# A change to a kernel

A Trainium2 kernel in raw Bass. Each change is traced through the code before it is run; then its result is given, and at the end why.

## The inputs

From the reference program:

~~~python
D_MODEL = 1024
BATCH = 1
SEQ = 512
DEPTH = 2
CHUNK = 64
Q_BLOCK = 128
N_MIXERS = 3
D_FF = 2816
EPS = 1e-6
A_HEADS = 8
A_KV_HEADS = 2
A_GROUP = A_HEADS // A_KV_HEADS
A_HEAD_DIM = 128
IDX_HEADS = 8
IDX_DIM = 64
TOPK_MAX = 256
A_SIZES = (A_HEADS * A_HEAD_DIM, A_KV_HEADS * A_HEAD_DIM, A_KV_HEADS * A_HEAD_DIM, IDX_HEADS * IDX_DIM, IDX_DIM, IDX_HEADS)
B_HEADS = 8
B_HEAD_DIM = 128
B_SIZES = (B_HEADS * B_HEAD_DIM, B_HEADS * B_HEAD_DIM, B_HEADS * B_HEAD_DIM, B_HEADS, B_HEADS * B_HEAD_DIM)
C_HEADS = 4
C_KEY_DIM = D_MODEL // 2
C_VAL_DIM = D_MODEL
C_HK = C_KEY_DIM // C_HEADS
C_HV = C_VAL_DIM // C_HEADS
C_GATE_RANK = 16
C_GATE_TAU = 16.0
C_SIZES = (C_KEY_DIM, C_KEY_DIM, C_VAL_DIM, C_VAL_DIM, C_GATE_RANK)
N_A = len(range(0, DEPTH, N_MIXERS))
N_B = len(range(1, DEPTH, N_MIXERS))
N_C = len(range(2, DEPTH, N_MIXERS))
kernel_name = "hybrid_dsa_fox_gla_macaron_adaln"
_drawn_inputs = setup_inputs
def setup_inputs(seed: int = 0) -> dict:
    key = jax.random.key(seed)
    ks = jax.random.split(key, 24)
    nrm = lambda k, shape, s: jax.random.normal(k, shape, jnp.float32) * s
    D = D_MODEL
    return {
        "x": nrm(ks[0], (BATCH, SEQ, D), 1.0),
        "c": nrm(ks[1], (BATCH, D), 1.0),
        "mod_w": nrm(ks[2], (DEPTH, D, 9 * D), 0.5 * D ** -0.5),
        "mod_b": nrm(ks[3], (DEPTH, 9 * D), 0.02),
        "ffn1_w_gu": nrm(ks[4], (DEPTH, D, 2 * D_FF), D ** -0.5),
        "ffn1_w_down": nrm(ks[5], (DEPTH, D_FF, D), D_FF ** -0.5),
        "ffn2_w_gu": nrm(ks[6], (DEPTH, D, 2 * D_FF), D ** -0.5),
        "ffn2_w_down": nrm(ks[7], (DEPTH, D_FF, D), D_FF ** -0.5),
        "post_gain": 1.0 + nrm(ks[8], (DEPTH, D), 0.02),
        "dsa_w_in": nrm(ks[9], (N_A, D, sum(A_SIZES)), D ** -0.5),
        "dsa_q_gain": 1.0 + nrm(ks[10], (N_A, A_HEAD_DIM), 0.02),
        "dsa_k_gain": 1.0 + nrm(ks[11], (N_A, A_HEAD_DIM), 0.02),
        "dsa_w_out": nrm(ks[12], (N_A, A_HEADS * A_HEAD_DIM, D), (A_HEADS * A_HEAD_DIM) ** -0.5),
        "fox_w_in": nrm(ks[13], (N_B, D, sum(B_SIZES)), D ** -0.5),
        "fox_f_bias": jax.random.uniform(ks[14], (N_B, B_HEADS), jnp.float32, 1.0, 4.0),
        "fox_q_gain": 1.0 + nrm(ks[15], (N_B, B_HEAD_DIM), 0.02),
        "fox_k_gain": 1.0 + nrm(ks[16], (N_B, B_HEAD_DIM), 0.02),
        "fox_w_out": nrm(ks[17], (N_B, B_HEADS * B_HEAD_DIM, D), (B_HEADS * B_HEAD_DIM) ** -0.5),
        "gla_w_in": nrm(ks[18], (N_C, D, sum(C_SIZES)), D ** -0.5),
        "gla_w_gate_up": nrm(ks[19], (N_C, C_GATE_RANK, C_KEY_DIM), C_GATE_RANK ** -0.5),
        "gla_b_gate": nrm(ks[20], (N_C, C_KEY_DIM), 0.1),
        "gla_o_gain": 1.0 + nrm(ks[21], (N_C, C_HV), 0.02),
        "gla_w_out": nrm(ks[22], (N_C, C_VAL_DIM, D), C_VAL_DIM ** -0.5),
    }
def setup_inputs(seed=0):
    import zlib
    import numpy as np
    out = dict(_drawn_inputs(seed))
    spreads = {}
    factors = {'dsa_q_gain': 8.0, 'dsa_k_gain': 8.0, 'fox_q_gain': 21.596, 'fox_k_gain': 8.0}
    for name, (base, spread) in spreads.items():
        noise = np.random.default_rng([zlib.crc32(name.encode()), seed]).standard_normal(out[name].shape)
        drawn = base * np.exp(spread * noise) if base else spread * noise
        out[name] = __import__('jax').numpy.asarray(drawn.astype(out[name].dtype))
    for name, factor in factors.items():
        out[name] = (out[name] * factor).astype(out[name].dtype)
    return out
~~~

## The kernel

This version passes the check below. Parts that the changes do not touch are left out, as marked.

~~~python
from contextlib import ExitStack
import concourse.bass as bass
from concourse import mybir
from concourse.alu_op_type import AluOpType as ALU
F32 = mybir.dt.float32
F32R = mybir.dt.float32r
BF16 = mybir.dt.bfloat16
ACT = mybir.ActivationFunctionType
P = 128
D = 1024
SEQ = 512
KT = D // P
NB = SEQ // P
# ... lines 14 to 17 left out
HEADS = 8
# ... lines 19 to 21 left out
IDX_HEADS = 8
IDX_DIM = 64
# ... lines 24 to 37 left out
BOFF = [0, 128, 384, 768]
KEYS = 1280
TOFF = [0, 512, 896, 1152]
# ... lines 41 to 57 left out
    first = FFN_TILES[f] + per_third * t + 2 * pair
    return range(first, first + 2)
def down_tiles(f, t, d):
    if f >= 2 or t == 2:
# ... lines 62 to 67 stand in the diff
        def sb(name, shape, dt=F32):
            return ctx.enter_context(nc.sbuf_tensor(name, shape, dt))
        def sem(name):
            return ctx.enter_context(nc.semaphore(name))
# ... lines 72 to 74 left out
        xT = sb("xT", [P, KT, SEQ])
        h_hi = sb("h_hi", [P, KT, SEQ], F32R)
        h_lo = sb("h_lo", [P, KT, SEQ], F32R)
        hid_hi = sb("hid_hi", [P, KT, SEQ], F32R)
        hid_lo = sb("hid_lo", [P, KT, SEQ], F32R)
        mod_tile = sb("mod_tile", [P, D])
        cond = sb("cond", [P, D])
        act_tmp = sb("act_tmp", [P, 2, SEQ])
        dve_tmp = sb("dve_tmp", [P, 2, SEQ])
        sq = sb("sq", [P, 2, SEQ])
        ssum = sb("ssum", [P, SEQ])
        ident = sb("ident", [P, P])
# ... lines 87 to 102 left out
        rowsum = sb("rowsum", [P, 4, NB])
        rowinv = sb("rowinv", [P, 4, NB])
        iw = sb("iw", [P, NB * 8])
        top8 = sb("top8", [P, 8])
        qk = sb("qk", [P, 4, SEQ], F32R)
        pt_hi = sb("pt_hi", [P, KEYS], F32R)
        pt_lo = sb("pt_lo", [P, KEYS], F32R)
# ... lines 110 to 113 left out
        def piece(at, n):
            return arena[:, at:at + n]
        mod_slot = [piece(D * n, D) for n in range(6)] + [mod_tile[:, :], act_tmp.rearrange("p a n -> p (a n)")]
        ring_slot = [mod_tile[:, :]] + [piece(n * D, D) for n in (2, 3, 4)]
        def tile_slot(t):
            return mod_slot[t % MOD_SLOTS] if t < MOD_FIRST else ring_slot[t % MOD_RING]
        gains = cols[:, GAIN_AT:GAIN_AT + 2 * KT]
        f_bias = cols[0:HEADS, HEAD_AT + 4:HEAD_AT + 5]
        def head_gain(n):
# ... lines 123 to 129 stand in the diff
        dsa_vT = piece(1280, 2 * SEQ).rearrange("p (t n) -> p t n", t=2)
        dsa_S = [piece(KEYS * (1 + n), KEYS) for n in range(4)]
        gain_sum, gain_sq = piece(0, SEQ), piece(SEQ, 2 * SEQ).rearrange("p (t n) -> p t n", t=2)
        fox_qk = piece(0, 2 * SEQ).rearrange("p (t n) -> p t n", t=2)
        fox_vT = piece(1024, SEQ)
        fox_sig = piece(1536, 2 * SEQ).rearrange("p (t n) -> p t n", t=2)
        fox_nb = piece(2560, 2 * SEQ).rearrange("p (t n) -> p t n", t=2)
        fox_S = [piece(3584, KEYS), piece(4864, KEYS)]
        cum = piece(4864, SEQ)
        cum_hi, cum_lo = hid_hi[0:HEADS, KT - 1, :], hid_lo[0:HEADS, KT - 1, :]
        low = [ctx.enter_context(nc.psum_tensor(f"bank{i}", [P, SEQ], F32)) for i in range(4)]
        middle = ctx.enter_context(nc.psum_tensor("bank45", [P, 2, SEQ], F32))
        high = [ctx.enter_context(nc.psum_tensor(f"bank{i}", [P, SEQ], F32)) for i in (6, 7)]
        bank = [b[:, :] for b in low] + [middle[:, n, :] for n in range(2)] + [b[:, :] for b in high]
# ... lines 144 to 149 stand in the diff
        c_in, cols_in, const_ready, bf_ready, one_added = (
            sem("c_in"), sem("cols_in"), sem("const_ready"), sem("bf_ready"), sem("one_added"))
        silu_ready, cond_spread, cond_kept, first_added = (
            sem("silu_ready"), sem("cond_spread"), sem("cond_kept"), sem("first_added"))
        first_in = [sem(f"first_in{s}") for s in range(MOD_SLOTS)]
        ring_in = [sem(f"ring_in{s}") for s in range(MOD_RING)]
        mod_done, h_full = sem("mod_done"), sem("h_full")
        sq_ready, ssum_added, stat_done = sem("sq_ready"), sem("ssum_added"), sem("stat_done")
        var_ready, rstd_ready, root_ready, rb_ready = sem("var_ready"), sem("rstd_ready"), sem("root_ready"), sem("rb_ready")
        normed, h_rounded, h_ready = sem("normed"), sem("h_rounded"), sem("h_ready")
        act_out, hid_rounded, hid_ready = sem("act_out"), sem("hid_rounded"), sem("hid_ready")
# ... lines 161 to 166 stand in the diff
        v_turned, v_rounded, v_ready = sem("v_turned"), sem("v_rounded"), sem("v_ready")
        q_rounded, q_split, qk_normed, qk_rounded = sem("q_rounded"), sem("q_split"), sem("qk_normed"), sem("qk_rounded")
        s_done, masked, negmax_ready, exp_done, p_ready = (
            sem("s_done"), sem("masked"), sem("negmax_ready"), sem("exp_done"), sem("p_ready"))
        p_turned, pt_rounded, pt_ready = sem("p_turned"), sem("pt_rounded"), sem("pt_ready")
        inverted, pv_done, gated = sem("inverted"), sem("pv_done"), sem("gated")
        fz_ready, ls_ready, cum_ready = sem("fz_ready"), sem("ls_ready"), sem("cum_ready")
        nb_done, nb_ready = sem("nb_done"), sem("nb_ready")
        gsq_ready, gsum_added = sem("gsq_ready"), sem("gsum_added")
        stored = sem("stored")
        block = ctx.enter_context(nc.Block())
        @block.sync
        def _(sp):
# ... lines 180 to 199 left out
            for f in range(4):
                for t, (f0, k) in enumerate(THIRDS):
# ... lines 202 to 217 left out
        def _(pool):
            pool.memset(ident[:, :], 0.0).then_inc(const_ready, 1)
# ... lines 220 to 230 left out
            def job(j, n, at=0):
                pool.wait_ge(var_ready, j + 1)
                pool.tensor_tensor(rstd[:, j % 2, at:at + n], var[:, j % 2, at:at + n], minus_half[:, 0:n], ALU.pow)\
                    .then_inc(rstd_ready, 1)
            job(0, 4)
            def first_lo(s):
                pool.wait_ge(hi_ready, s + 1)
                pool.wait_ge(lo_ready, s)
                pool.tensor_tensor(wlo[:, s, :, :], wraw[:, s, :, :], whi[:, s, :, :].bitcast(F32), ALU.subtract)\
                    .then_inc(lo_ready, 1)
            for k in range(KT):
# ... lines 242 to 245 left out
                pool.tensor_tensor(h_lo[:, k, :], sq[:, k % 2, :], h_hi[:, k, :].bitcast(F32), ALU.subtract)\
# ... lines 247 to 253 left out
            def lo(n):
                pool.wait_ge(hi_ready, n + 1)
                pool.wait_ge(lo_ready, n)
                pool.tensor_tensor(wlo[:, n % RING, :, :], wraw[:, n % RING, :, :],
                                   whi[:, n % RING, :, :].bitcast(F32), ALU.subtract).then_inc(lo_ready, 1)
            lo(DSA_BASE + 10)
            lo(DSA_BASE + 11)
            job(2, 8)
            for j in range(HEADS):
                if j == HEADS - 1:
                    job(3, NB * EARLY)
                pool.wait_ge(q_rounded, j + 1)
                pool.tensor_tensor(hid_lo[:, j, :], act_tmp[:, j % 2, :], hid_hi[:, j, :].bitcast(F32), ALU.subtract)\
# ... lines 267 to 282 stand in the diff
            for t in range(FFN_TILES[2], FFN_TILES[3]):
                fetch(t)
            job(8, 4)
# ... lines 286 to 297 left out
        def _(act):
            def hi(s, i=0):
# ... lines 300 to 304 left out
                act.activation(whi[:, s % RING, :, :], wraw[:, s % RING, :, :], ACT.Copy).then_inc(hi_ready, 1)
# ... lines 306 to 324 left out
            def first_h(k):
# ... lines 326 to 331 left out
                act.activation(h_hi[:, k, :], sq[:, k % 2, :], ACT.Copy).then_inc(h_rounded, 1)
            def ffn(f, st):
                for t, (f0, k) in enumerate(THIRDS):
                    up, down = third_units(f, t)
                    def up_body(up, i, h0):
                        for q in range(2):
# ... lines 338 to 345 left out
                            act.activation(hid_hi[:, bass.ds(i * 2 + h0 + q, 1), :], dve_tmp[:, q:q + 1, :], ACT.Copy)\
                                .then_inc(hid_rounded, 1)
# ... lines 348 to 372 left out
            def exps(J, S, b):
                act.wait_ge(negmax_ready, J + 1)
                slot = J % len(S)
                sb_ = S[slot][:, BOFF[b]:BOFF[b] + (b + 1) * P]
# ... lines 377 to 384 stand in the diff
            act.dma_start(cond[0:1, :], cvec[0:1, :]).then_inc(c_in, 16)
            act.dma_start(cols[:, :], columns[:, :]).then_inc(cols_in, 16)
            act.wait_ge(c_in, 16)
# ... lines 388 to 398 left out
            act.activation(cond[:, :], cond_wide, ACT.Copy).then_inc(cond_kept, 1)
# ... lines 400 to 402 left out
            def iq_unit(n, count):
                act.wait_ge(unit_done, U + n + 2)
                act.activation(hid_hi[:, n, :], bank[(U + n + 1) % 2], ACT.Copy).then_inc(iq_rounded, 1)
                for m in range(count):
                    hi(U + 4 + n + m + (1 if n else 0))
            def relus(g):
# ... lines 409 to 417 stand in the diff
                act.activation(sq[:, g, :], bank[n % 2], ACT.Square).then_inc(qk_sq, 1)
                act.wait_ge(evicted, n)
                act.activation(dsa_k[:, g, :], bank[n % 2], ACT.Copy, scale=kgain[:, 0:1]).then_inc(evicted, 1)
                hi(n + 4)
            def dsa_v_unit(g, n):
                act.wait_ge(unit_done, n + 1)
                act.wait_ge(evicted, n)
                act.activation(dsa_vT[:, g, :], bank[n % 2][:, :], ACT.Copy).then_inc(evicted, 1)
                hi(n + 4)
            iq_unit(0, 2)
            iq_unit(1, 1)
# ... lines 429 to 442 stand in the diff
                    for g in range(KV_HEADS):
                        act.wait_ge(qk_normed, g + 1)
                        act.activation(qk[:, g, :], dsa_k[:, g, :], ACT.Copy).then_inc(qk_rounded, 1)
# ... lines 446 to 451 left out
                act.activation(act_tmp[:, j % 2, :], bank[n % 2][:, :], ACT.Copy, scale=head_gain(0))\
                    .then_inc(evicted, 1)
                act.wait_ge(evicted, n + 1)
                act.activation(hid_hi[:, j, :], act_tmp[:, j % 2, :], ACT.Copy).then_inc(q_rounded, 1)
                hi(n + 4)
            dsa_v_unit(1, U + 16)
# ... lines 458 to 472 stand in the diff
            round_h(3, 1, 0)
            ffn(2, 5)
            round_h(4, 1, 1)
# ... lines 476 to 483 left out
            def fox_units(j):
# ... lines 485 to 492 left out
                act.activation(fox_nb[:, j % 2, :], bank[OB][:, :], ACT.Copy).then_inc(nb_ready, 1)
                act.wait_ge(unit_done, n + 3)
                act.wait_ge(evicted, n + 2)
                act.activation(fox_vT, bank[n % 2][:, :], ACT.Copy).then_inc(evicted, 1)
                for q in range(2):
                    act.wait_ge(qk_normed, 3 + 2 * j + q)
                    act.activation(qk[:, q, :], fox_qk[:, q, :], ACT.Copy).then_inc(qk_rounded, 1)
                act.wait_ge(v_turned, 3 + j)
                act.activation(v_hi[:, j % 2, :, :], bank[VB][:, :], ACT.Copy).then_inc(v_rounded, 1)
# ... lines 502 to 507 left out
            for j in range(HEADS + 1):
                J = HEADS + j
# ... lines 510 to 517 left out
                if j:
                    act.wait_ge(gated, j)
                    act.activation(hid_hi[:, j - 1, :], dve_tmp[:, 1, :], ACT.Copy).then_inc(hid_rounded, 1)
# ... lines 521 to 526 left out
        def _(dve):
            links = [0]
            def link(ins):
                links[0] += 1
                ins.then_inc(linked, 1)
                dve.wait_ge(linked, links[0])
            def lo(s, i=0):
                if s >= UNITS:
                    return
                dve.wait_ge(hi_ready, s + 1 + RING * i)
                dve.tensor_tensor(wlo[:, s % RING, :, :], wraw[:, s % RING, :, :], whi[:, s % RING, :, :].bitcast(F32),
                                  ALU.subtract).then_inc(lo_ready, 1)
# ... lines 539 to 556 left out
            def split_roots(j, n):
                dve.wait_ge(rstd_ready, j + 1)
                link(dve.tensor_copy(root[:, j % 2, 0, 0:n], rstd[:, j % 2, 0:n]))
                dve.tensor_tensor(root[:, j % 2, 1, 0:n], rstd[:, j % 2, 0:n], root[:, j % 2, 0, 0:n].bitcast(F32),
                                  ALU.subtract).then_inc(root_ready, 1)
# ... lines 562 to 586 left out
            def norm(v, st, layer, which, fused=False):
# ... lines 588 to 602 left out
                for k in range(KT):
                    if k >= 2:
                        dve.wait_ge(h_ready, KT * v + k - 1)
                    dve.scalar_tensor_tensor(out=dve_tmp[:, k % 2, :], in0=xT[:, k, :], scalar=column[:, k:k + 1],
                                             in1=bank[RB][:, :], op0=ALU.mult, op1=ALU.mult).then_inc(normed, 1)
# ... lines 608 to 614 left out
            def add_x(s, d, i, g):
                dve.wait_ge(unit_done, s + 1 + 4 * i)
                dve.scalar_tensor_tensor(out=xT[:, bass.ds(i * 4 + d, 1), :], in0=bank[s % 4][:, :].unsqueeze(1),
                                         scalar=g[:, bass.ds(i * 4 + d, 1)], in1=xT[:, bass.ds(i * 4 + d, 1), :],
                                         op0=ALU.mult, op1=ALU.add).then_inc(evicted, 1)
            def down_stats(down, st, g):
                for d in range(KT):
# ... lines 622 to 629 left out
                    if d:
                        lo(down + d + 3)
            def ffn(f, st):
                for t, (f0, k) in enumerate(THIRDS):
                    up, down = third_units(f, t)
                    tile0 = HID_BASE[("ffn", f)] + f0
                    pair0 = PAIR_BASE[f] + f0
                    for n in range(k):
                        s, q = up + 2 * n, n % 2
                        dve.wait_ge(act_out, pair0 + n + 1)
                        dve.tensor_tensor(dve_tmp[:, q, :], act_tmp[:, q, :], bank[(s + 1) % 4][:, :], ALU.mult)\
                            .then_inc(evicted, 2)
                        lo(s + 4)
                        lo(s + 5)
                        dve.wait_ge(hid_rounded, tile0 + n + 1)
                        dve.tensor_tensor(hid_lo[:, n, :], dve_tmp[:, q, :], hid_hi[:, n, :].bitcast(F32),
                                          ALU.subtract).then_inc(hid_ready, 1)
# ... lines 647 to 650 left out
                    if t < 2:
                        for d in range(KT):
                            add_x(down + d, d, 0, gate)
                            lo(down + d + 4)
# ... lines 655 to 658 left out
            def post(st, layer):
                spread_rstd(st)
                for d in range(KT):
                    at = KT * layer + d
                    dve.scalar_tensor_tensor(out=xT[:, d, :], in0=xT[:, d, :], scalar=gains[:, at:at + 1],
                                             in1=bank[RB][:, :], op0=ALU.mult, op1=ALU.mult).then_inc(posted, 1)
# ... lines 665 to 673 stand in the diff
                slot = J % len(S)
                dve.wait_ge(masked, NB * (J + 1))
                dve.tensor_scalar(negmax[:, slot, :], rowmax[:, slot, :], -1.0, None, ALU.mult)\
                    .then_inc(negmax_ready, 1)
            def invert_sums(J, S):
                slot = J % len(S)
                dve.wait_ge(exp_done, NB * (J + 1))
                link(dve.reciprocal(rowinv[:, slot, :], rowsum[:, slot, :]))
            def normalise(J, S, b):
                slot = J % len(S)
# ... lines 684 to 690 stand in the diff
            def split_v(slot, src, n):
                dve.wait_ge(v_rounded, n)
                dve.tensor_tensor(v_lo[:, slot, :, :], src[:, :].rearrange("p (b n) -> p b n", b=NB),
                                  v_hi[:, slot, :, :].bitcast(F32), ALU.subtract).then_inc(v_ready, 1)
            dve.wait_ge(const_ready, 6)
            dve.tensor_copy(ident_r[:, :], ident[:, :])
            dve.tensor_copy(ident_b[:, :], ident[:, :]).then_inc(bf_ready, 1)
# ... lines 698 to 700 left out
            dve.tensor_scalar(kgain[:, 0:1], head_gain(1), float(HD) ** 0.5, None, ALU.mult)
            dve.tensor_scalar(kgain[:, 1:2], head_gain(3), float(HD) ** 0.5, None, ALU.mult).then_inc(one_added, 1)
# ... lines 703 to 712 left out
            def first_norm(k):
# ... lines 714 to 716 left out
                dve.scalar_tensor_tensor(out=dve_tmp[:, k % 2, :], in0=xT[:, k, :], scalar=modc[:, KT + k:KT + k + 1],
                                         in1=bank[RB][:, :], op0=ALU.mult, op1=ALU.mult).then_inc(normed, 1)
            first_norm(0)
            lo(0)
            lo(1)
# ... lines 722 to 729 left out
            def iq_unit(n):
                dve.wait_ge(iq_rounded, n + 1)
                dve.tensor_tensor(hid_lo[:, n, :], bank[(U + n + 1) % 2], hid_hi[:, n, :].bitcast(F32), ALU.subtract)\
                    .then_inc(evicted, 1)
            def index_sums(g):
                for m in range(6 * g, 6 * g + 6):
                    b, head = m % 3 + 1, m // 3
                    w, at = (b + 1) * P, 8 * b + head
# ... lines 738 to 747 stand in the diff
            dve.tensor_copy(ikx[0:72, :], bank[U % 2][0:72, :]).then_inc(evicted, 1)
            iq_unit(0)
            lo(U + 4)
# ... lines 751 to 771 stand in the diff
            link(dve.memset(mask[0:CHUNK, P - CHUNK:P], MASKED))
            def top_k(b, r0, r1):
                w = (b + 1) * P
                sc = mask[:, BOFF[b]:BOFF[b] + w]
                if r0 == 0:
                    link(dve.memset(mask[0:CHUNK, BOFF[b] + w - CHUNK:BOFF[b] + w], OUTSIDE))
                for r in range(r0, r1):
                    link(dve.max(top8[:, :], sc))
                    link(dve.match_replace(out=sc, in_to_replace=top8[:, :], in_values=sc, imm_value=TAKEN))
                if r1 == TOPK // 8:
                    link(dve.tensor_scalar(sc, sc, (TAKEN + OUTSIDE) / 2, MASKED, ALU.is_gt, ALU.mult))
            top_k(1, 0, 13)
            dve.wait_ge(qk_stat, 1)
            dve.tensor_scalar(var[:, 0, 0:8], bank[STAT][:, 0:8], 1.0, HD * EPS, ALU.mult, ALU.add)\
# ... lines 786 to 789 left out
            for g in range(KV_HEADS):
                dve.wait_ge(k_rb, g + 1)
                dve.tensor_tensor(dsa_k[:, g, :], dsa_k[:, g, :], bank[K_BANK[g]][:, :], ALU.mult)\
                    .then_inc(qk_normed, 1)
            top_k(2, 4, 7)
            for g in range(KV_HEADS):
                dve.wait_ge(qk_rounded, g + 1)
                dve.tensor_tensor(qk[:, 2 + g, :], dsa_k[:, g, :], qk[:, g, :].bitcast(F32), ALU.subtract)\
                    .then_inc(k_ready, 1)
# ... lines 799 to 801 left out
            dve.tensor_scalar(var[:, 1, 0:NB * EARLY], bank[STAT][:, 0:NB * EARLY], 1.0, HD * EPS, ALU.mult,
                              ALU.add).then_inc(var_ready, 1)
            top_k(3, 10, 16)
            dve.wait_ge(qk_stat, 1 + HEADS)
# ... lines 806 to 828 stand in the diff
                        split_v(g, bank[T_BANK[g]], g + 1)
# ... lines 830 to 839 stand in the diff
            ffn(1, 3)
            norm(3, 3, 1, 0, fused=True)
            for d in range(KT):
                dve.scalar_tensor_tensor(out=xT[:, d, :], in0=xT[:, d, :], scalar=gains[:, d:d + 1],
                                         in1=bank[POST_RB][:, :], op0=ALU.mult, op1=ALU.mult).then_inc(posted, 1)
# ... lines 845 to 853 left out
            dve.scalar_tensor_tensor(out=z_small, in0=z, scalar=-1.0, in1=z, op0=ALU.mult, op1=ALU.min)\
                .then_inc(fz_ready, 1)
            lo(U + 4)
            dve.wait_ge(ls_ready, 2)
            link(dve.scalar_tensor_tensor(out=z, in0=z, scalar=0.0, in1=z_small, op0=ALU.min, op1=ALU.subtract))
            link(dve.tensor_tensor_scan(cum[0:HEADS, :], sq[0:HEADS, 0, :], z, 0.0, ALU.mult, ALU.subtract))
            link(dve.tensor_copy(cum_hi, cum[0:HEADS, :]))
            dve.tensor_tensor(cum_lo, cum[0:HEADS, :], cum_hi.bitcast(F32), ALU.subtract).then_inc(cum_ready, 1)
            def fox_units(j):
                n = U + 1 + 4 * j
                for q, g in enumerate((head_gain(2), kgain[:, 1:2])):
                    dve.wait_ge(qk_sq, 11 + 2 * j + q)
                    if j:
                        dve.wait_ge(k_ready, 2 + 2 * j)
                    dve.tensor_scalar(fox_qk[:, q, :], bank[(n + q) % 2][:, :], g, None, ALU.mult).then_inc(evicted, 1)
                    lo(n + q + 4)
                dve.wait_ge(qk_stat, 10 + j)
                dve.tensor_scalar(var[:, (9 + j) % 2, 0:8], bank[STAT][:, 0:8], 1.0, HD * EPS, ALU.mult, ALU.add)\
# ... lines 872 to 877 left out
                for q in range(2):
                    dve.wait_ge(qk_rounded, 3 + 2 * j + q)
                    dve.tensor_tensor(qk[:, 2 + q, :], fox_qk[:, q, :], qk[:, q, :].bitcast(F32), ALU.subtract)\
                        .then_inc(k_ready, 1)
# ... lines 882 to 886 left out
            for j in range(HEADS + 1):
                J = HEADS + j
# ... lines 889 to 899 left out
                if j:
                    dve.wait_ge(pv_done, J)
                    dve.wait_ge(hid_ready, HID_BASE["fox"] + j - 1)
                    dve.tensor_tensor(dve_tmp[:, 1, :], bank[OB][:, :], fox_sig[:, (j - 1) % 2, :], ALU.mult)\
                        .then_inc(gated, 1)
                    dve.wait_ge(hid_rounded, HID_BASE["fox"] + j)
                    dve.tensor_tensor(hid_lo[:, j - 1, :], dve_tmp[:, 1, :], hid_hi[:, j - 1, :].bitcast(F32),
                                      ALU.subtract).then_inc(hid_ready, 1)
# ... lines 908 to 921 left out
        def _(pe):
# ... lines 923 to 931 left out
            def unit(s, i, dst, K, A_hi, A_lo, free, ready=None):
# ... lines 933 to 935 left out
                for k in range(K):
                    if ready is not None:
                        pe.wait_ge(hid_rounded, ready + k + 1)
                    with_hi(dst, s, k, A_hi[:, k, :], k == 0)
                    if ready is not None:
                        pe.wait_ge(hid_ready, ready + k + 1)
                    ins = with_lo(dst, s, k, A_lo[:, k, :], k == K - 1)
                ins.then_inc(unit_done, 1)
            def pair(s, i, banks, free, v=None):
# ... lines 945 to 947 left out
                for k in range(KT):
# ... lines 949 to 954 left out
                    for q in range(2):
                        ins = with_lo(bank[banks[q]][:, :], s + q, k, h_lo[:, k, :], k == KT - 1)
                ins.then_inc(unit_done, 2)
            def spread(dst, j, at):
                for b in range(NB):
                    for part in range(2):
                        column = root[:, j % 2, part, at + b:at + b + 1].broadcast_to([P, P])
                        ins = pe.matmul(dst[:, b * P:(b + 1) * P], column, ident_r[:, :], start=(part == 0),
                                        stop=(part == 1))
                return ins
            def stat(st):
# ... lines 966 to 981 left out
                for b in range(NB):
                    ins = pe.matmul(bank[OB][:, b:b + 1], sq[:, 1, b * P:(b + 1) * P], ones[:, 0:1], start=False,
                                    stop=True, skip_group_check=True)
                ins.then_inc(stat_done, 1)
# ... lines 986 to 993 left out
            def ffn(f, v):
                for t, (f0, k) in enumerate(THIRDS):
# ... lines 996 to 1010 left out
                    tile0 = HID_BASE[("ffn", f)] + f0
                    def down_body(i, q0, n):
                        for q in range(q0, n):
                            s = down + q
                            unit(s, i, bank[s % 4][:, :], k, hid_hi, hid_lo, s - 3, tile0 if q == 0 else None)
                    if t < 2:
                        with pe.Fori(0, 2) as i:
                            down_body(i, 0, 4)
                    else:
                        down_body(0, 0, KT)
# ... lines 1021 to 1034 stand in the diff
                        ins = pe.matmul(bank[OB][:, t * P:SEQ], V[:, v, t, :], PT[:, cols_], start=(t == n == 0),
                                        stop=(t == NB - 1 and n == 2))
                ins.then_inc(pv_done, 1)
            def score(dst, q_hi, q_lo, k_hi, k_lo, last):
                pe.matmul(dst, q_hi, k_hi, start=True, stop=False)
                pe.matmul(dst, q_hi, k_lo, start=False, stop=False)
                return pe.matmul(dst, q_lo, k_hi, start=False, stop=last)
            def first_stat():
                pe.wait_ge(const_ready, 6)
                pe.wait_ge(silu_ready, 1)
                for n in range(2):
                    ins = pe.matmul(bank[4 + n], ones[0:1, :], cond[0:1, n * SEQ:(n + 1) * SEQ], start=True, stop=True)
                ins.then_inc(cond_spread, 1)
                pe.wait_ge(first_added, KT - 1)
                for b in range(NB):
                    ins = pe.matmul(bank[OB][:, b:b + 1], ssum[:, b * P:(b + 1) * P], ones[:, 0:1], start=(b == 0),
                                    stop=True, skip_group_check=True)
                ins.then_inc(stat_done, 1)
                pe.wait_ge(root_ready, 1)
                spread(bank[RB], 0, 0).then_inc(rb_ready, 1)
            def first_units():
                def part(q0, k):
# ... lines 1057 to 1061 left out
                    for q in (q0, q0 + 1):
                        ins = with_lo(bank[q][:, :], q, k, h_lo[:, k, :], k == KT - 1)
                    return ins
# ... lines 1065 to 1075 left out
            pair(U, 0, (U % 2, (U + 1) % 2), U, 1)
            def plain(n):
                unit(U + n, 0, bank[(U + n) % 2], KT, h_hi, h_lo, U + n - 1)
            def dots(g):
# ... lines 1080 to 1104 stand in the diff
                for b in range(NB):
                    ins = pe.matmul(bank[STAT][:, NB * g + b:NB * g + b + 1], sq[:, g, b * P:(b + 1) * P],
                                    ones[:, 0:1], start=True, stop=True)
            ins.then_inc(qk_stat, 1)
            def dsa_q_stat(j):
# ... lines 1110 to 1114 left out
                for b in range(NB):
                    ins = pe.matmul(bank[STAT][:, NB * j + b:NB * j + b + 1], sq[:, j % 2, b * P:(b + 1) * P],
                                    ones[:, 0:1], start=True, stop=True)
                ins.then_inc(qk_stat, 1)
# ... lines 1119 to 1129 left out
            pe.wait_ge(evicted, U + 17)
            for g in range(KV_HEADS):
                for b in range(NB):
                    ins = pe.transpose(bank[T_BANK[g]][:, b * P:(b + 1) * P], dsa_vT[:, g, b * P:(b + 1) * P],
# ... lines 1134 to 1146 stand in the diff
                    if kind == 0 and j >= lag:
                        turn_of(b)
                    if kind == 1 and j < HEADS:
                        score_of(b)
# ... lines 1151 to 1163 stand in the diff
            stat(2)
            ffn(1, 2)
            stat(3)
# ... lines 1167 to 1170 left out
            def fox_units(j):
# ... lines 1172 to 1179 left out
                head = ident_r[0:HEADS, j:j + 1].broadcast_to([HEADS, P])
                pe.matmul(bank[OB][:, :], head, cum_hi, start=True, stop=False)
                pe.matmul(bank[OB][:, :], head, cum_lo, start=False, stop=True).then_inc(nb_done, 1)
                pe.wait_ge(qk_sq, 12 + 2 * j)
                for q in range(2):
                    for b in range(NB):
                        ins = pe.matmul(bank[STAT][:, NB * q + b:NB * q + b + 1], act_tmp[:, q, b * P:(b + 1) * P],
                                        ones[:, 0:1], start=True, stop=True)
                ins.then_inc(qk_stat, 1)
# ... lines 1189 to 1193 left out
                if j:
                    pe.wait_ge(masked, NB * (HEADS + j))
                for b in range(NB):
                    ins = pe.transpose(bank[VB][:, b * P:(b + 1) * P], fox_vT[:, b * P:(b + 1) * P], ident[:, :])
                ins.then_inc(v_turned, 1)
                unit(n + 3, 0, bank[(n + 1) % 2][:, :], KT, h_hi, h_lo, n + 2)
            def fox_score(j, b):
                if b == 0:
                    pe.wait_ge(k_ready, 4 + 2 * j)
                    pe.wait_ge(v_ready, 3 + j)
                pe.wait_ge(masked, NB * (HEADS + j) + b - 1)
# ... lines 1205 to 1210 left out
            for j in range(HEADS + 1):
                J = HEADS + j
                def pv_of():
                    pe.wait_ge(nb_ready, min(j + 1, HEADS))
                    if j >= 2:
                        pe.wait_ge(gated, j - 1)
                    pv(J - 1, (j - 1) % 2)
# ... lines 1218 to 1230 left out
HID_BASE = {("ffn", 0): 0, "dsa": 22, ("ffn", 1): 30, ("ffn", 2): 52, "fox": 74, ("ffn", 3): 82}
PAIR_BASE = [0, 22, 44, 66]
def _units(np, i):
# ... lines 1234 to 1246 left out
    dsa = [tiles(w, 2048)] + [tiles(w, 1536 + P * j) for j in range(4)]
# ... lines 1248 to 1284 left out
~~~

## The check

Each version is built for the chip and then run in the instruction-level simulator with its race detector on. The run must end, and the outputs must be finite and agree with the reference within bounds. A version can fail by a data race, a semaphore race, a deadlock, NaN or inf, wrong values, a read of memory that it has not written, or a refusal by the build. The simulator fills memory that was never written with NaN and refuses most reads of bytes that still belong to an earlier tile.

## Change 1, to the kernel above

~~~diff
--- before.py
+++ after.py
@@ -62,6 +62,8 @@
         return range(0)
     first = FFN_TILES[f] + 24 * t + 16 + d
     return range(first, first + 1)
+def turned_before(J):
+    return 3 * min(J, HEADS) + NB * max(J - HEADS, 0)
 def build(nc, xt, cvec, columns, mod_t, w_units, out):
     ctx = ExitStack()
     with ctx:
@@ -123,7 +125,7 @@
             return cols[:, HEAD_AT + n:HEAD_AT + n + 1]
         mask = piece(0, KEYS)
         ik_hi, ik_lo = hid_hi[:, 4, :], hid_lo[:, 4, :]
-        relu = piece(3328, 2 * SEQ).rearrange("p (t n) -> p t n", t=2)
+        relu = piece(2304, 4 * SEQ).rearrange("p (t n) -> p t n", t=4)
         ikx = piece(4352, SEQ)
         ikd = piece(4864, SEQ)
         dsa_k = piece(5376, 2 * SEQ).rearrange("p (t n) -> p t n", t=2)
@@ -144,6 +146,9 @@
         cond_wide = middle.rearrange("p a n -> p (a n)")
         S_BANK, T_BANK, KV_BANK, STAT, RB, MODB, OB, VB = (4, 5), (6, 2), (2, 3), 3, 6, 5, 7, 4
         K_BANK = (2, 6)
+        DOT_BANK = (2, 3, 4, 5, 6, 7)
+        DSA_S_BANK = (4, 5, 0, 1)
+        TURNS = [(0, 1, 6), (1, 2, 2), (2, 4, 3)]
         raw_in = [sem(f"raw_in{s}") for s in range(RING)]
         hi_ready, lo_ready, unit_done, evicted = sem("hi_ready"), sem("lo_ready"), sem("unit_done"), sem("evicted")
         x_in = [sem(f"x_in{k}") for k in range(KT)]
@@ -161,6 +166,7 @@
         posted = sem("posted")
         linked = sem("linked")
         iq_rounded, ik_rounded, ik_split = sem("iq_rounded"), sem("ik_rounded"), sem("ik_split")
+        iw_ready = sem("iw_ready")
         ik_spread, iw_turned, dots_done, relu_ready, relu_used = (
             sem("ik_spread"), sem("iw_turned"), sem("dots_done"), sem("relu_ready"), sem("relu_used"))
         qk_sq, qk_stat, k_rb, k_ready = sem("qk_sq"), sem("qk_stat"), sem("k_rb"), sem("k_ready")
@@ -267,16 +273,17 @@
                     .then_inc(q_split, 1)
                 lo(DSA_BASE + 12 + j)
             job(4, NB * (HEADS - EARLY), NB * EARLY)
-            for j in range(HEADS):
+            for j in range(1, HEADS):
                 slot = j % len(dsa_S)
                 pool.wait_ge(inverted, j + 1)
+                pool.wait_ge(p_ready, NB)
                 for b in range(NB):
                     sb_ = dsa_S[slot][:, BOFF[b]:BOFF[b] + (b + 1) * P]
                     pool.tensor_scalar(sb_, sb_, rowinv[:, slot, b:b + 1], None, ALU.mult).then_inc(p_ready, 1)
             job(5, 4)
             for t in range(FFN_TILES[1], FFN_TILES[2]):
                 if t == FFN_TILES[1]:
-                    pool.wait_ge(p_turned, NB * HEADS)
+                    pool.wait_ge(p_turned, turned_before(HEADS))
                 fetch(t)
             job(6, 4)
             job(7, 4)
@@ -377,8 +384,8 @@
                 act.activation(sb_, sb_, ACT.Exp, bias=negmax[:, slot, b:b + 1], scale=1.0,
                                accum_out=rowsum[:, slot, b:b + 1]).then_inc(exp_done, 1)
             def round_pt(J, t):
-                act.wait_ge(p_turned, NB * J + t + 1)
-                if J and t == 0:
+                act.wait_ge(p_turned, turned_before(J) + t + 1)
+                if t == 0:
                     act.wait_ge(pv_done, J)
                 act.activation(pt_hi[:, TOFF[t]:TOFF[t] + (NB - t) * P],
                                bank[T_BANK[t % 2]][:, 0:(NB - t) * P], ACT.Copy).then_inc(pt_rounded, 1)
@@ -409,9 +416,9 @@
                 for m in range(6 * g, 6 * g + 6):
                     w = (m % 3 + 2) * P
                     act.wait_ge(dots_done, m + 1)
-                    if m >= 2:
-                        act.wait_ge(relu_used, m - 1)
-                    act.activation(relu[:, m % 2, 0:w], bank[S_BANK[m % 2]][:, 0:w], ACT.Relu).then_inc(relu_ready, 1)
+                    if m >= 4:
+                        act.wait_ge(relu_used, m - 3)
+                    act.activation(relu[:, m % 4, 0:w], bank[DOT_BANK[m % 6]][:, 0:w], ACT.Relu).then_inc(relu_ready, 1)
             def dsa_k_unit(g):
                 n = U + 5 + g
                 act.wait_ge(unit_done, n + 1)
@@ -429,14 +436,14 @@
             act.wait_ge(ik_spread, 32)
             for r, src in ((0, ikx), (64, ikd)):
                 act.activation(ik_hi[r:r + 64, :], src[r:r + 64, :], ACT.Copy).then_inc(ik_rounded, 1)
+            iq_unit(2, 1)
             relus(0)
-            iq_unit(2, 1)
+            iq_unit(3, 1)
             relus(1)
-            iq_unit(3, 1)
+            dsa_k_unit(0)
             relus(2)
-            dsa_k_unit(0)
+            dsa_k_unit(1)
             relus(3)
-            dsa_k_unit(1)
             dsa_v_unit(0, U + 7)
             for j in range(HEADS):
                 if j == 2:
@@ -458,15 +465,19 @@
             for g in range(KV_HEADS):
                 act.wait_ge(v_turned, g + 1)
                 act.activation(v_hi[:, g, :, :], bank[T_BANK[g]][:, :], ACT.Copy).then_inc(v_rounded, 1)
-            for j in range(HEADS + 3):
-                for b in range(NB):
-                    if j >= 3:
-                        round_pt(j - 3, b)
-                    if 1 <= j <= HEADS:
+            for j in range(HEADS + 4):
+                if 3 <= j < HEADS + 3:
+                    for g, (t0, t1, at) in enumerate(TURNS):
+                        w = TOFF[t1] - TOFF[t0] if t1 < NB else KEYS - TOFF[t0]
+                        act.wait_ge(p_turned, 3 * (j - 3) + g + 1)
+                        act.activation(pt_hi[:, TOFF[t0]:TOFF[t0] + w], bank[at][:, 0:w], ACT.Copy)\
+                            .then_inc(pt_rounded, 1)
+                if j >= 4:
+                    act.wait_ge(pv_done, j - 3)
+                    act.activation(hid_hi[:, j - 4, :], bank[OB], ACT.Copy).then_inc(hid_rounded, 1)
+                if 1 <= j <= HEADS:
+                    for b in range(NB):
                         exps(j - 1, dsa_S, b)
-                if j >= 3:
-                    act.wait_ge(pv_done, j - 2)
-                    act.activation(hid_hi[:, j - 3, :], bank[OB][:, :], ACT.Copy).then_inc(hid_rounded, 1)
             down_stats(U + 17, 2)
             round_h(2, 0, 2)
             ffn(1, 3)
@@ -665,9 +676,9 @@
             def mask_rows(J, S, b, bias, scale):
                 dve.wait_ge(s_done, NB * J + b + 1)
                 if J >= len(S) and b == 0:
-                    dve.wait_ge(p_turned, NB * (J - len(S) + 1))
+                    dve.wait_ge(p_turned, turned_before(J - len(S) + 1))
                 w, slot = (b + 1) * P, J % len(S)
-                dve.tensor_tensor_reduce(out=S[slot][:, BOFF[b]:BOFF[b] + w], in0=bank[S_BANK[b % 2]][:, 0:w],
+                dve.tensor_tensor_reduce(out=S[slot][:, BOFF[b]:BOFF[b] + w], in0=bank[(DSA_S_BANK[b] if S is dsa_S else S_BANK[b % 2])][:, 0:w],
                                          in1=bias, scale=scale, scalar=-3e38, op0=ALU.add, op1=ALU.max,
                                          accum_out=rowmax[:, slot, b:b + 1]).then_inc(masked, 1)
             def negate_max(J, S):
@@ -684,7 +695,7 @@
                 sb_ = S[slot][:, BOFF[b]:BOFF[b] + (b + 1) * P]
                 dve.tensor_scalar(sb_, sb_, rowinv[:, slot, b:b + 1], None, ALU.mult).then_inc(p_ready, 1)
             def split_pt(J, t):
-                dve.wait_ge(pt_rounded, NB * J + t + 1)
+                dve.wait_ge(pt_rounded, turned_before(J) + t + 1)
                 at, w = TOFF[t], (NB - t) * P
                 dve.tensor_tensor(pt_lo[:, at:at + w], bank[T_BANK[t % 2]][:, 0:w], pt_hi[:, at:at + w].bitcast(F32),
                                   ALU.subtract).then_inc(pt_ready, 1)
@@ -738,10 +749,10 @@
                     sc = mask[:, BOFF[b]:BOFF[b] + w]
                     dve.wait_ge(relu_ready, m + 1)
                     if head == 0:
-                        ins = dve.tensor_scalar(sc, relu[:, m % 2, 0:w], iw[:, at:at + 1], None, ALU.mult)
+                        ins = dve.tensor_scalar(sc, relu[:, m % 4, 0:w], iw[:, at:at + 1], None, ALU.mult)
                     else:
                         dve.wait_ge(relu_used, m - 2)
-                        ins = dve.scalar_tensor_tensor(out=sc, in0=relu[:, m % 2, 0:w], scalar=iw[:, at:at + 1],
+                        ins = dve.scalar_tensor_tensor(out=sc, in0=relu[:, m % 4, 0:w], scalar=iw[:, at:at + 1],
                                                        in1=sc, op0=ALU.mult, op1=ALU.add)
                     ins.then_inc(relu_used, 1)
             dve.wait_ge(unit_done, U + 2)
@@ -751,21 +762,22 @@
             lo(U + 5)
             iq_unit(1)
             lo(U + 6)
-            dve.wait_ge(iw_turned, 1)
-            link(dve.tensor_scalar(iw[:, :], bank[T_BANK[0]][:, 0:NB * 8], float(IDX_HEADS * IDX_DIM) ** -0.5, None,
-                                   ALU.mult))
             for n, (r, src) in enumerate(((0, ikx), (64, ikd))):
                 dve.wait_ge(ik_rounded, n + 1)
                 dve.tensor_tensor(ik_lo[r:r + 64, :], src[r:r + 64, :], ik_hi[r:r + 64, :].bitcast(F32), ALU.subtract)\
                     .then_inc(ik_split, 1)
-            index_sums(0)
             iq_unit(2)
             lo(U + 7)
-            index_sums(1)
+            dve.wait_ge(iw_turned, 1)
+            link(dve.tensor_scalar(iw[:, :], bank[T_BANK[0]][:, 0:NB * 8], float(IDX_HEADS * IDX_DIM) ** -0.5, None,
+                                   ALU.mult))
+            dve.sem_inc(iw_ready, 1)
+            index_sums(0)
             iq_unit(3)
             lo(U + 8)
+            index_sums(1)
+            lo(U + 9)
             index_sums(2)
-            lo(U + 9)
             index_sums(3)
             dve.wait_ge(relu_used, 3 * IDX_HEADS)
             link(dve.memset(mask[:, 0:P], 0.0))
@@ -806,23 +818,35 @@
             dve.tensor_scalar(var[:, 0, NB * EARLY:], bank[STAT][:, NB * EARLY:NB * HEADS], 1.0, HD * EPS, ALU.mult,
                               ALU.add).then_inc(var_ready, 1)
             dve.wait_ge(rstd_ready, 4)
-            for j in range(HEADS + 3):
+            for j in range(HEADS + 4):
                 if j == EARLY:
                     dve.wait_ge(rstd_ready, 5)
                 if 2 <= j <= HEADS + 1:
                     slot = (j - 2) % len(dsa_S)
                     dve.wait_ge(exp_done, NB * (j - 1))
-                    dve.reciprocal(rowinv[:, slot, :], rowsum[:, slot, :]).then_inc(inverted, 1)
-                if j >= 3:
-                    split_pt(j - 3, 0)
-                for b in range(NB):
-                    if j >= 3 and b < NB - 1:
-                        split_pt(j - 3, b + 1)
-                    if j < HEADS:
+                    if j == 2:
+                        link(dve.reciprocal(rowinv[:, slot, :], rowsum[:, slot, :]))
+                        dve.sem_inc(inverted, 1)
+                        for b in range(NB):
+                            normalise(0, dsa_S, b)
+                    else:
+                        dve.reciprocal(rowinv[:, slot, :], rowsum[:, slot, :]).then_inc(inverted, 1)
+                if 3 <= j < HEADS + 3:
+                    for g, (t0, t1, at) in enumerate(TURNS):
+                        w = TOFF[t1] - TOFF[t0] if t1 < NB else KEYS - TOFF[t0]
+                        cols_ = slice(TOFF[t0], TOFF[t0] + w)
+                        dve.wait_ge(pt_rounded, 3 * (j - 3) + g + 1)
+                        dve.tensor_tensor(pt_lo[:, cols_], bank[at][:, 0:w], pt_hi[:, cols_].bitcast(F32),
+                                          ALU.subtract).then_inc(pt_ready, 1)
+                if j >= 4:
+                    dve.wait_ge(hid_rounded, HID_BASE["dsa"] + j - 3)
+                    dve.tensor_tensor(hid_lo[:, j - 4, :], bank[OB][:, :], hid_hi[:, j - 4, :].bitcast(F32),
+                                      ALU.subtract).then_inc(hid_ready, 1)
+                if j < HEADS:
+                    for b in range(NB):
                         at = NB * j + b
                         mask_rows(j, dsa_S, b, mask[:, BOFF[b]:BOFF[b] + (b + 1) * P],
                                   rstd[:, int(j < EARLY), at:at + 1])
-                if j < HEADS:
                     negate_max(j, dsa_S)
                 if j == 1:
                     for g in range(KV_HEADS):
@@ -830,10 +854,6 @@
                 if j == HEADS:
                     dve.wait_ge(lo_ready, U + 20)
                     lo(U + 20)
-                if j >= 3:
-                    dve.wait_ge(hid_rounded, HID_BASE["dsa"] + j - 2)
-                    dve.tensor_tensor(hid_lo[:, j - 3, :], bank[OB][:, :], hid_hi[:, j - 3, :].bitcast(F32),
-                                      ALU.subtract).then_inc(hid_ready, 1)
             dve.wait_ge(mod_done, 6 * KT)
             down_stats(U + 17, 2, modc[:, 5 * KT:6 * KT])
             norm(2, 2, 0, 2)
@@ -1021,14 +1041,13 @@
             def turn_p(J, S, t):
                 if t == 0:
                     pe.wait_ge(p_ready, NB * (J + 1))
-                if J or t >= 2:
-                    pe.wait_ge(pt_ready, NB * J + t - 1)
+                pe.wait_ge(pt_ready, turned_before(J) + t - 1)
                 for b in range(t, NB):
                     ins = pe.transpose(bank[T_BANK[t % 2]][:, (b - t) * P:(b - t + 1) * P],
                                        S[J % len(S)][:, BOFF[b] + t * P:BOFF[b] + (t + 1) * P], ident[:, :])
                 ins.then_inc(p_turned, 1)
             def pv(J, v):
-                pe.wait_ge(pt_ready, NB * (J + 1))
+                pe.wait_ge(pt_ready, turned_before(J + 1))
                 for t in range(NB):
                     cols_ = slice(TOFF[t], TOFF[t] + (NB - t) * P)
                     for n, (V, PT) in enumerate(((v_hi, pt_hi), (v_hi, pt_lo), (v_lo, pt_hi))):
@@ -1080,25 +1099,26 @@
                 pe.wait_ge(evicted, U + 2 + g)
                 for m in range(6 * g, 6 * g + 6):
                     b, head = m % 3 + 1, m // 3
-                    if m >= 2:
-                        pe.wait_ge(relu_ready, m - 1)
+                    if m >= 6:
+                        pe.wait_ge(relu_ready, m - 5)
                     r = 64 * (head % 2)
                     w = (b + 1) * P
-                    score(bank[S_BANK[m % 2]][:, 0:w], hid_hi[r:r + 64, head // 2, b * P:w],
+                    score(bank[DOT_BANK[m % 6]][:, 0:w], hid_hi[r:r + 64, head // 2, b * P:w],
                           hid_lo[r:r + 64, head // 2, b * P:w], ik_hi[r:r + 64, 0:w], ik_lo[r:r + 64, 0:w], True)\
                         .then_inc(dots_done, 1)
             plain(2)
+            plain(3)
             pe.wait_ge(ik_spread, 32)
             for b in range(NB):
                 ins = pe.transpose(bank[T_BANK[0]][:, 8 * b:8 * b + 8], act_tmp[0:8, 0, b * P:(b + 1) * P],
                                    ident[0:8, 0:8])
             ins.then_inc(iw_turned, 1)
             pe.wait_ge(ik_split, 2)
+            pe.wait_ge(iw_ready, 1)
             dots(0)
             for g in range(1, 4):
-                plain(2 + g)
+                plain(3 + g)
                 dots(g)
-            plain(6)
             plain(7)
             pe.wait_ge(qk_sq, 2)
             for g in range(KV_HEADS):
@@ -1134,13 +1154,27 @@
                                        ident[:, :])
                 ins.then_inc(v_turned, 1)
             def dsa_score(j, b):
-                if j or b >= 2:
-                    pe.wait_ge(masked, NB * j + b - 1)
-                if b == 0 and j < HEADS:
+                if j:
+                    pe.wait_ge(masked, NB * (j - 1) + b + 1)
+                elif b == 0:
+                    pe.wait_ge(k_ready, 2)
+                if b == 0:
                     pe.wait_ge(q_split, j + 1)
                 w, g = (b + 1) * P, j // GROUP
-                score(bank[S_BANK[b % 2]][:, 0:w], hid_hi[:, j, b * P:w], hid_lo[:, j, b * P:w], qk[:, g, 0:w],
+                score(bank[DSA_S_BANK[b]][:, 0:w], hid_hi[:, j, b * P:w], hid_lo[:, j, b * P:w], qk[:, g, 0:w],
                       qk[:, 2 + g, 0:w], True).then_inc(s_done, 1)
+            def dsa_turn(j):
+                pe.wait_ge(p_ready, NB * (j + 1))
+                pe.wait_ge(pt_ready, 3 * j)
+                for t0, t1, at in TURNS:
+                    n = 0
+                    for t in range(t0, t1):
+                        for b in range(t, NB):
+                            ins = pe.transpose(bank[at][:, n * P:(n + 1) * P],
+                                               dsa_S[j % len(dsa_S)][:, BOFF[b] + t * P:BOFF[b] + (t + 1) * P],
+                                               ident[:, :])
+                            n += 1
+                    ins.then_inc(p_turned, 1)
             def heads(j, lag, score_of, turn_of, pv_of):
                 order = [(0, 0), (0, 1), (1, 0), (0, 2), (1, 1), (0, 3), (1, 2), (1, 3), (2, 0)]
                 for kind, b in order:
@@ -1151,13 +1185,17 @@
                     if kind == 2 and j >= lag:
                         pv_of()
             for j in range(HEADS + 3):
-                def pv_of():
+                if j == 3:
+                    pe.wait_ge(v_ready, 2)
+                if j >= 3:
+                    dsa_turn(j - 3)
+                if j < HEADS:
+                    for b in range(NB):
+                        dsa_score(j, b)
+                if j >= 3:
                     if j >= 4:
                         pe.wait_ge(hid_ready, HID_BASE["dsa"] + j - 3)
                     pv(j - 3, (j - 3) // GROUP)
-                if j == 3:
-                    pe.wait_ge(v_ready, 2)
-                heads(j, 3, lambda b: dsa_score(j, b), lambda t: turn_p(j - 3, dsa_S, t), pv_of)
             for d in range(KT):
                 s = U + 17 + d
                 unit(s, 0, bank[s % 4][:, :], KT, hid_hi, hid_lo, s - 1, HID_BASE["dsa"] if d == 0 else None)
~~~

### Trace

1. Hunks in diff order.
- `turned_before(J)`: cumulative turn count, 3 per DSA head, then 4 per FOX head.
- `relu`: four slots at arena 2304..4352.
- `DOT_BANK`, `DSA_S_BANK`, `TURNS`: new bank maps.
- `iw_ready`: new semaphore.
- Pool: normalises heads 1..7 and gates its fetch on `p_turned`.
- ACT `round_pt`: new counts. `relus`: 4 slots, 6 banks. ACT order: `iq_unit(2)`, `iq_unit(3)` and both `dsa_k_unit` calls move ahead of the `relus` group they used to follow. ACT head loop: rounds three groups, evicts one trip later.
- DVE: `mask_rows`, `split_pt`, `index_sums`, the order around `iw`, and the head loop.
- PE: `turn_p`, `pv`, `dots`, order of `plain`, `dsa_score`, `dsa_turn`, head loop.

2. `relu` space. 2304 + 4*512 = 4352, where `ikx` starts. `dsa_vT` spans 1280..2304 and `mask` spans 0..1280. No overlap with the data live in that phase. The slot wait `relu_used >= m - 3` at m=4 asks for 1, the use of m=0, which shares slot 0. At m=23 it asks for 20, the use of m=19, also slot 3. The reuse is exact.

3. Deadlock in the index phase? The evicted counts are `ikx` U+1, iq0 U+2, iq1 U+3, iq2 U+4, iq3 U+5, k0 U+6, k1 U+7. `plain(3)` asks for U+2, given by DVE `iq_unit(1-1)`, that is iq0. ACT `iq_unit(2)` waits for `unit_done` U+4, which is `plain(3)`, now before the dots. ACT `iq_unit(3)` waits for U+5, `plain(4)`, which PE issues after `dots(0)`; the trips m=0..5 have no `relu_ready` wait. `dsa_k_unit(0)` wants U+6, `plain(5)`, behind `dots(1)`, whose m=11 wants `relu_ready` 6, given by `relus(0)`. `dsa_k_unit(1)` wants U+7, `plain(6)`, behind `dots(2)`, whose m=17 wants 12, given by `relus(1)`. Every producer stands earlier on its own queue, so no cycle appears.

4. `iw` in bank 6: PE transposes into `bank[T_BANK[0]]` and DVE reads it; m=4 then writes bank 6. DVE `link(...)` waits for that read to complete before `dve.sem_inc(iw_ready, 1)`, and PE waits `iw_ready` before `dots(0)`. That closes the reuse, and the increment is no early signal, because the link wait comes first.

5. Bank reuse inside `dots`: m=6 takes bank 2 after `relu_ready >= 1`, the read of m=0. m=23 takes bank 7 after 18, the read of m=17. Both exact. The last six products, m=18..23, occupy banks 2,3,4,5,6,7, and inside `dots` nothing waits for their reads (`relu_ready` 19..24).

6. Who next writes those banks? After `dots(3)` PE issues `plain(7)` (bank 0 or 1), then `pe.wait_ge(qk_sq, 2)`, then directly `pe.matmul(bank[STAT][:, NB * g + b:...], sq[:, g, ...], ...)` with STAT = 3. The hunk ends at the `for g` line and the printed loop body follows it, so no hidden wait sits between. Bank 3 was last written at m=19 (19 % 6 = 1, `DOT_BANK[1]` = 3). Its reader is ACT `act.activation(relu[:, 3, 0:w], bank[3][:, 0:w], ACT.Relu)` with w = (1 + 2)*128 = 384, in `relus(3)`.

7. Does `qk_sq >= 2` cover that read? The second increment is the Square of `dsa_k_unit(1)`. ACT order is now `relus(2)`, `dsa_k_unit(1)`, `relus(3)`. The Square therefore precedes the read of bank 3. In the earlier order `relus(3)` stood before `dsa_k_unit(1)`, and the dots lived in banks 4 and 5, so STAT was never one of their banks.

8. Does anything else order it?
- `plain(7)` asks for evicted U+6, made by `dsa_k_unit(0)`, before `relus(2)`.
- Its weights: `hi(U + 7)` comes from ACT `iq_unit(2, 1)` (U+4+2+0+1), and `lo(U + 7)` from DVE after `iq_unit(2)`, both before the first sums.
- The highest `relu_ready` PE has seen is 18.
- `dots(3)` asks for evicted U+5.
The entry lines of `unit` are left out, but its printed argument is U+6. No printed edge leads from ACT's m=19 read (`relu_ready` 20) to PE's STAT matmul. The matmul writes columns 0..7 with `start=True` and the Relu reads columns 0..383 in all partitions, so the bytes overlap as well as the bank. The Trainium skill's PSUM page says that a TensorE write and a ScalarE access on one bank and quadrant must be semaphore-guarded, since the hardware does not arbitrate. This is a write after read that nothing orders.

9. Banks 2 and 6 (K_BANK) are read at m=18 and m=22. The DVE line that lets the K roots proceed, `var[:, 0, 0:8]`, stands after all `index_sums` and `top_k(1, 0, 13)`, so the spread that needs those roots follows every relu read. Only STAT is exposed.

10. Scores into banks 0 and 1 at j=0: PE waited `evicted, U + 17` before the V transposes, so every projection is out of them. Banks 4 and 5 were last read by relus at m=20 and 21, behind `k_ready` 2. For j >= 1, `masked >= NB*(j-1)+b+1` is exactly the read of the same bank by the previous head.

11. Turns: widths are 512 (bank 6), 384 (bank 2) and 256+128 = 384 (bank 3). `t=3` lands at offset 256, matching TOFF[3] - TOFF[2]. `dsa_turn(j)` waits `pt_ready, 3 * j`, the splits of the previous head. ACT overwrites `pt_hi` for head 1 after `p_turned` 4, and PE issued `pv(0)` before that turn. TensorE matmuls complete in program order by the skill's TensorE page, so the old operand has been read. The totals 24 and `turned_before(8)` = 24 agree for Pool and FOX.

12. `p_ready`: DVE gives 1..4 for head 0, and Pool waits `p_ready, NB` before head 1, so two incrementers stay apart. `link` protects `rowinv` for DVE's own scalar read. OB: PE waits `hid_ready` BASE+1 at j=4 before `pv(1)`; DVE makes it after reading bank 7. That holds.

13. Weighing: the head-loop rewrite holds in its printed lines. The index phase has one open edge, between ACT's Relu of m=19 from bank 3 and PE's K statistics into bank 3, because `dsa_k_unit(1)` moved ahead of `relus(3)`. It is missing on every schedule and comes early in the run. The forecast is a data race on PSUM bank 3.

Verdict before the run: it fails with a data race (chance of passing: 5 in 100).

### Result

The version failed with a data race.

~~~text
PsumBankConflict: PSUM bank conflict (core 0): PE WRITE(bank3) and the earlier Activation READ(bank3) both use PSUM bank 3, partitions 0-31, and nothing orders them: the earlier instruction is Activation instruction #197 and engine PE is only synchronized with Activation instructions through #193.
Prior Instruction I-1703 : ACT Activation wait:S[relu_used]>=16 out=[dt.float32@arena_set+3840:[[6400, 128], [1, 384]]] in=[dt.float32@bank3_set:[[512, 128], [1, 384]], 0, 1, 0] func=ActivationFunctionType.Relu  update:S[relu_ready]++1
Current Instruction I-7645 :  PE Matmult wait:S[qk_sq]>=2 out=[dt.float32@bank3_set:[[512, 128], [1, 1]]] in=[dt.float32@ones_set:[[128, 128], [1, 1]], dt.float32@sq_set:[[1024, 128], [1, 128]]] start_tensor_calc=True stop_tensor_calc=True tile_size=(128, 128) tile_position=(0, 0) 
~~~

## Trying a fix

Steps 6 to 8 found this fault. Activation #197, with `relu_used` >= 16, is m=19 (slot 3, arena 3840), reading bank 3. PE's wait for `qk_sq` 2 reaches only #193, the Square of `dsa_k_unit(1)`. PE needs its own `relu_ready` wait before STAT; 24 also covers banks 2 to 7.

~~~diff
--- before.py
+++ after.py
@@ -1121,4 +1121,5 @@
                 dots(g)
             plain(7)
+            pe.wait_ge(relu_ready, 3 * IDX_HEADS)
             pe.wait_ge(qk_sq, 2)
             for g in range(KV_HEADS):
~~~

`relu_ready` ends at exactly 24, and the wait stands after all 24 products are issued. ACT's last Relus need `dots_done` up to 24 and `relu_used` up to 20; DVE supplies the latter from the index sums, which come before its `qk_stat` wait. So no cycle appears, and every bank of the products is free before STAT. The rewritten head loop has not yet been reached in the run; its printed counts agree, but left-out lines keep some risk. Chance of passing: 86 in 100.

The patched version passed the check.

The run confirms that the index phase ends without a deadlock and that the rewritten head loop passes; the patched version was not run on a chip. The patch cures the fault. For bank 3 alone `relu_ready` 20 would be enough; 24 also holds the K statistics behind the Relus of m=20 to 23, so that overlap is given up. The banks, the four relu slots and the new order of the change all stay.

## Why change 1 failed

The deciding rule is in the Trainium skill's PSUM page: a TensorE write and a ScalarE read of one bank and quadrant need a semaphore, as hardware does not arbitrate. In the kernel before the change, `relus(3)` preceded the Square of `dsa_k_unit(1)`, and the dots used banks 4 and 5, never bank 3. A chip could raise `PSUM_COLLISION` or feed m=19 wrong scores if the two meet; not run.

The trace in hindsight. The forecast was right, and by the real cause. Steps 6 to 8 decided it, and they hold: bank 3 from 19 % 6 = 1, the Square ahead of `relus(3)`, and 18 as PE's highest `relu_ready`. Step 8 admitted that the entry lines of `unit` are left out; the message confirms that nothing there orders the pair. Step 9 leans partly on left-out PE lines for the K spread. The passing run supports steps 3, 11 and 12 in the simulator: the relaxed index phase does not deadlock, and the `TURNS` groups and the delayed evictions raise no conflict. It does not test by itself what steps 9 and 10 say of the index reads of banks 2, 4, 5 and 6, since in the patched version the added wait puts every index Relu before PE's later writes to those banks; there the printed waits are the evidence.

To carry over. When a change spreads a pipeline over more PSUM banks or reorders the reading engine's queue, take each later writer on another engine of every bank concerned. Check that a wait, or a chain of waits through other engines, puts it after the last read of that bank and quadrant. An increment that the reorder moved ahead of the read does not serve by itself.
